# A change to a kernel

A Trainium2 kernel in raw Bass. Each change is traced through the code before it is run; then its result is given, and at the end why.

## The inputs

From the reference program:

~~~python
D_MODEL = 1024
BATCH = 1
SEQ = 128
DEPTH = 1
DEC_BATCH = 1
DEC_SEQ = 128
PAST_LEN = 128
GRID_W = 64
EPS = 1e-6
SSM_WIDTH = D_MODEL // 2
SSM_GROUP = 16
SSM_GROUPS = SSM_WIDTH // SSM_GROUP
SSM_STATE = 64
MLA_HEADS = 8
QK_NOPE = 64
QK_ROPE = 32
V_DIM = 64
Q_RANK = 384
KV_RANK = 256
MLA_WIDTH = MLA_HEADS * V_DIM
MIX_WIDTH = SSM_WIDTH + MLA_WIDTH
IN_WIDTH = SSM_WIDTH + Q_RANK + KV_RANK + QK_ROPE
IN_SPLITS = (SSM_WIDTH, SSM_WIDTH + Q_RANK, SSM_WIDTH + Q_RANK + KV_RANK)
ROPE_BASE = 10000.0
Q_BLOCK = 128
N_KEYS = 128
N_EXPERTS = N_KEYS * N_KEYS
PEER_HEADS = 8
PEER_TOPK = 16
KEY_DIM = 128
TOKEN_BLOCK = 128
kernel_name = "hymba_s5_mla_peer_prefix_dit"
F32 = jnp.float32
~~~

The reference program's inputs, by name, type and shape:

~~~text
x_prompt: float32 [1, 128, 1024]
x_sample: float32 [1, 128, 1024]
c: float32 [1, 1024]
cache_ckv: float32 [1, 1, 128, 256]
cache_krope: float32 [1, 1, 128, 32]
state_ssm: float32 [1, 1, 2, 2, 32, 64]
c_ctx: float32 [1024]
w_mod: float32 [1, 1024, 6144]
b_mod: float32 [1, 6144]
norm1: float32 [1, 1024]
w_in: float32 [1, 1024, 1184]
ssm_lam_re: float32 [1, 2, 32, 64]
ssm_lam_im: float32 [1, 2, 32, 64]
ssm_log_dt: float32 [1, 2, 32]
ssm_b_re: float32 [1, 2, 32, 64, 16]
ssm_b_im: float32 [1, 2, 32, 64, 16]
ssm_c_re: float32 [1, 2, 32, 16, 64]
ssm_c_im: float32 [1, 2, 32, 16, 64]
ssm_d: float32 [1, 512]
w_glu: float32 [1, 512, 512]
q_norm: float32 [1, 384]
w_uq: float32 [1, 384, 768]
kv_norm: float32 [1, 256]
w_uk: float32 [1, 256, 512]
w_uv: float32 [1, 256, 512]
w_out: float32 [1, 1024, 1024]
norm2: float32 [1, 1024]
w_query: float32 [1, 1024, 2048]
sub_keys: float32 [1, 8, 2, 128, 128]
u_table: float32 [1, 16384, 1024]
v_table: float32 [1, 16384, 1024]
final_norm: float32 [1024]
~~~

## The kernel

This version passes the check below. Parts that the changes do not touch are left out, as marked.

~~~python
import math
from contextlib import ExitStack
import numpy as np
import concourse.bass as bass
from concourse import mybir
F32 = mybir.dt.float32
U32 = mybir.dt.uint32
ALU = mybir.AluOpType
ACT = mybir.ActivationFunctionType
AX = mybir.AxisListType
P = 128
G = 2
D = 1024
KD = D // P
# ... lines 15 to 19 left out
NC = SSM // P
STEP = 4
CHUNKS = P // STEP
SL = CHUNKS + 1
POWERS = 10
QR, KVR, ROPE, NOPE, VD = 384, 256, 32, 64, 64
QKV = QR + ROPE + KVR
HEADS = 8
QK = NOPE + ROPE
SCALE = QK ** -0.5
PH, TOPK, NKEYS = 8, 16, 128
HI = PH * 2
PICKS = PH * TOPK
BATCH = 4
NB = PICKS // BATCH
NU = G * NB
DEEP = 12
UNITS = 8
UP = PICKS * G // UNITS
PAGE = 2048
MAGIC = 12582912.0
INV_2PI = 1.0 / (2.0 * math.pi)
C1 = 6.28125
C2 = 2.0 * math.pi - C1
LOW = -3.0e38
TWO_PI = 6.283185
PAGES = [(f"mod0.{k}", (0, 1, 2, 3, 4, 5, 0, 1)[k]) for k in range(8)]
PAGES += [("in_u.0", 2), ("in_u.1", 3), ("qkv.0", 4), ("qkv.1", 5), ("qkv.2", 0), ("mod1.0", 1), ("uq", 6), ("ukv", 7)]
PAGES += [(f"mod1.{k}", 1 + k % 3) for k in range(1, 8)] + [("glu", 3), ("out0.1", 1), ("out0.0", 2)]
PAGES += [("mod2a.0", 15), ("mod2a.1", 8), ("out1.1", 14), ("out1.0", 13), ("mod2a.2", 9), ("mod2a.3", 15), ("query0.0", 8), ("query0.1", 9)]
PAGES += [(f"mod2b.{i}", (15, 3)[i % 2]) for i in range(4)]
PAGES += [("query1.0", 7), ("query1.1", 6), ("query2.0", 1), ("query2.1", 14), ("query3.0", 8), ("query3.1", 9)]
ORDER = {name: n for n, (name, _) in enumerate(PAGES)}
SCORED = [0, 0, 1, 2, 4, 5, 3, 6, 7]
SEARCH = {2: (52, 1), 3: (75, 2)} | {u: (32 * u - 30, 2) for u in range(4, 8)}
def row_plan():
    free = [15, 3, LATE, 4, 5, 2, 13]
    arriving = {15: 0, 42: 15, 71: 6, 72: 7, 84: 1, 85: 14, 90: 8}
    rows, before, uses, queue = [], [], [], [(p, None) for p in free]
    count = {}
    for pick in range(PICKS * G):
        if pick in arriving:
            queue.insert(0, (arriving[pick], None))
        page_, prior = queue.pop(0)
        rows.append(page_)
# ... lines 65 to 76 stand in the diff
def added_rank(pick):
    return sum(p <= pick for p in ADDED)
def bank_plan():
    order = [("mq0", 5), ("xT_0_0", 6), ("xT_0_1", 7), ("xT_1_0", 0), ("xT_1_1", 1), ("mcol", 4), ("W_0_0", 2), ("W_0_1", 3),
             ("W_1_0", 5), ("W_1_1", 4), ("u_0", 6), ("u_1", 7), ("u_2", 2), ("u_3", 3),
             ("W_2_0", 6), ("W_2_1", 7), ("W_3_0", 2), ("W_3_1", 5), ("mq1", 3), ("K", 4), ("cq_0", 6), ("kv_0", 7)]
    five = [1, 2, 6, 7, 0]
    names = ["cqT_0", "ckvT_0", "q_0_0", "q_0_1", "k0", "v0", "qT_0_0", "qT_0_1", "kT_0_0", "kT_0_1",
             "s_0_0", "s_0_1", "pT_0_0", "pT_0_1", "row_g1_0_0", "row_g1_0_1", "at0", "glu0"]
    order += [(n, five[i % 5]) for i, n in enumerate(names)]
    order += [("mix_0_0", 0), ("mix_0_1", 7), ("mq2a", 3), ("mcs", 1), ("mcc", 2), ("glu1", 6), ("cq_1", 4), ("kv_1", 5),
              ("h2T_0_0", 1), ("h2T_0_1", 2), ("mq2b", 3), ("qry_0_0a", 6), ("sc_0_0a", 7), ("qry_0_0b", 1), ("sc_0_0b", 2),
              ("hlast", 7), ("back_0_0", 6), ("back_0_1", 7), ("mix_1_0", 2), ("mix_1_1", 6)]
    four = [7, 4, 5, 3]
    names = ["cqT_1", "ckvT_1", "k1", "v1", "k2", "v2", "q_1_0", "q_1_1", "kT_1_0", "kT_1_1", "kT_2_0", "kT_2_1", "qry_0_1",
             "qT_1_0", "qT_1_1", "sc_0_1", "s_1_0", "s_1_1", "s_1_2", "s_1_3", "pT_1_0", "pT_1_1", "pT_1_2", "pT_1_3", "at1",
             "row_g1_1_0", "row_g1_1_1", "qry_0_2", "h2T_1_0", "sc_0_2", "h2T_1_1", "back_1_0", "back_1_1",
             "qry_1_0", "sc_1_0", "qry_1_1", "sc_1_1", "qry_0_3", "sc_0_3", "qry_1_2", "sc_1_2", "qry_1_3", "sc_1_3",
             "row_g2_0_0", "row_g2_0_1", "row_g2_1_0", "row_g2_1_1"]
    order += [(n, four[i % 4]) for i, n in enumerate(names)]
    order += [(f"acc_{g}_{h}", 2 * g + h) for g in range(G) for h in range(2)]
    plan, uses = {}, [0] * 8
    for name, bank in order:
        uses[bank] += 1
        plan[name] = (bank, uses[bank])
    return plan
VEC = {"sh1": 0, "sc1": 1, "g1": 2, "sh2": 3, "sc2": 4, "g2": 5}
CONSTS = [("ccol", KD * G), ("lam", 3 * DT), ("h0", 4 * DT), ("dcol", NC), ("n1col", KD), ("n2col", KD), ("qncol", 3), ("kvcol", 2),
          ("iota", TOPK), ("chunk", SL), ("ident", P), ("phase", P), ("rope", 2 * ROPE)]
def layer(nc, x_prompt, x_sample, consts_in, powers_in, w_mod01, w_mod2, b_mod, w_in_u, w_in_qkv, bmat, cmat,
          w_glu, w_uq, kv_norm, w_ukv, w_out, w_query, keys, uv_table,
          final_norm, cache_ckv, cache_krope,
          y_prompt, y_sample, new_ckv, new_krope, new_ssm):
    plan = bank_plan()
    ROW, ROW_BEFORE, ROW_USE = row_plan()
    with ExitStack() as ctx:
        def sb(name, shape, dt=F32):
            return ctx.enter_context(nc.sbuf_tensor(name, shape, dt))
        def sem(name):
            return ctx.enter_context(nc.semaphore(name))
        WIN0 = 8 * PAGE
        Y0 = WIN0 + 128 + 4096
        Z0 = Y0 + 2 * DT * 6 * SP_
        TAB0 = Z0 + 2 * 4 * 8 * 2 * SL
        U0 = TAB0 + 2 * DT * SL
# ... lines 122 to 126 left out
        x = sb("x", [P, G, D])
        h = sb("h", [P, G, D])
# ... lines 129 to 165 left out
        dots, gel, wts = part(DEEP), part(DEEP), part(DEEP)
# ... lines 167 to 170 left out
        o = [12 * PAGE + DEEP * P]
# ... lines 172 to 226 left out
                self.vtok = tok[:, v0:v0 + 512 * blocks].rearrange("p (b n) -> p b n", b=blocks)
                self.probs = tok[:, 0:2048] if g else late[:, 0:HEADS * P]
                self.qT = late[:, qt0:kt0].rearrange("p (a n) -> p a n", a=HEADS)
                self.kT = late[:, kt0:kt0 + blocks * HEADS * P].rearrange("p (a b n) -> p a b n", a=HEADS, b=blocks)
                self.prT = late[:, kt0:kt0 + blocks * HEADS * P].rearrange("p (a n) -> p a n", n=P)
                c0 = 3072 if g else k0
                self.cqn = late[:, c0:c0 + QR]
                self.ckvn = late[:, c0 + QR:c0 + QR + blocks * KVR].rearrange("p (b n) -> p b n", b=blocks)
                self.cqT = cqT1[:, :].rearrange("p (k n) -> p k n", k=3) if g else late[:, qt0:qt0 + QR].rearrange("p (k n) -> p k n", k=3)
                self.ckvT = ckvT1 if g else late[:, qt0 + QR:qt0 + QR + KVR].rearrange("p (b k n) -> p b k n", b=1, k=2)
                self.per = 4 if g == 0 else 2
                self.banks = 2 + 2 * g
        att = [Attention(g) for g in range(G)]
        g1b = [late[:, 0:1024], late[:, 3072:4096]]
        tmpB = [late[:, 1024:2048], yb[:, 512:1536]]
        side = modrow[:, 0:3:2, :]
        g2b = late[:, 2048:4096].rearrange("p (g n) -> p g n", g=G)
        fnb, out2 = late[:, 4096:5120], late[:, 5120:6144]
        keys_sb = page(10).rearrange("p (i n) -> p i n", i=HI)
        s_sb = [late[:, 4096 + 512 * u:4608 + 512 * u] if u < 4 else late[:, 512 * (u - 4):512 * (u - 3)] for u in range(UNITS)]
        s2 = page(11)[:, 0:512].rearrange("p (i n) -> p i n", i=4)
        cand = page(11)[:, 512:1024].rearrange("p (a n) -> p a n", a=2)
        cand2 = page(11)[:, 1024:1536].rearrange("p (a n) -> p a n", a=2)
        hot = page(11)[:, 1024:2048]
        diag = page(12)[:, 0:DEEP * P].rearrange("p (k n) -> p k n", k=DEEP)
        root_diag = [diag[:, DEEP - 1, :], cqT1[:, 0:P]]
        def row_of(pick):
            return late[:, 0:PAGE] if ROW[pick] == LATE else page(ROW[pick])
        filled = [sem(f"bank{b}_filled") for b in range(8)]
        emptied = [sem(f"bank{b}_emptied") for b in range(8)]
        landed = {p: sem(f"page{p}_landed") for p in (0, 1, 2, 3, 4, 5, 6, 7, 8, 9, 13, 14, 15)}
        uq_tail_in = sem("uq_tail_in")
        mod_used = sem("mod_used")
        consts_here, powers_in_, x_in, b_in, c_in, brow_in, late_in = (
            sem(n) for n in ("consts_here", "powers_here", "x_in", "b_in", "c_in", "brow_in", "late_in"))
        kvb_in, keys_in, fn_in, cache_in = (sem(n) for n in ("kvb_in", "keys_in", "fn_in", "cache_in"))
        act_step, dve_step, pool_step, pool_set = sem("act_step"), sem("dve_step"), sem("pool_step"), sem("pool_set")
        silu_ready, dt_ready, lrp_ready, mag_ready, arg_ready, sine_ready, coef_used = (
            sem(n) for n in ("silu_ready", "dt_ready", "lrp_ready", "mag_ready", "arg_ready", "sine_ready", "coef_used"))
        angle_ready, tab_ready, xpow_ready, x0_ready, lag0_ready, ypow_ready = (
            sem(n) for n in ("angle_ready", "tab_ready", "xpow_ready", "x0_ready", "lag0_ready", "ypow_ready"))
        sqx_ready, rstdx_ready, xn_ready = sem("sqx_ready"), sem("rstdx_ready"), sem("xn_ready")
        cols_ready = sem("cols_ready")
        sqa_ready, rstda_ready, latent_ready, ckv_ready, krope_ready = (
            sem(n) for n in ("sqa_ready", "rstda_ready", "latent_ready", "ckv_ready", "krope_ready"))
        rad4_ready, dec_ready, bu_ready, bu_used, prod_ready, v_ready, g_ready, qd_ready, qp_ready, last_ready = (
            sem(n) for n in ("rad4_ready", "dec_ready", "bu_ready", "bu_used", "prod_ready", "v_ready", "g_ready",
                             "qd_ready", "qp_ready", "last_ready"))
        sum_ready, out_used, cols2_ready, rootd_ready = (sem(n) for n in ("sum_ready", "out_used", "cols2_ready", "rootd_ready"))
        ut_in, toep_in = ([sem(f"{n}_in{c}") for c in range(NC)] for n in ("ut", "toep"))
        y_ready, ysb_ready, ysh_ready, y_read, yg_ready, ygh_ready, ssm_ready = (
            sem(n) for n in ("y_ready", "ysb_ready", "ysh_ready", "y_read", "yg_ready", "ygh_ready", "ssm_ready"))
        q_ready, k_ready, nb_ready, exp_ready, rr_ready, probs_ready = (
            sem(n) for n in ("q_ready", "k_ready", "nb_ready", "exp_ready", "rr_ready", "probs_ready"))
        g1_ready, sq2_ready, rstd2_ready, h2_ready, g2_ready = (
            sem(n) for n in ("g1_ready", "sq2_ready", "rstd2_ready", "h2_ready", "g2_ready"))
        scores_ready, best_ready, gexp_ready, idx_ready, gates_ready = (
            sem(n) for n in ("scores_ready", "best_ready", "gexp_ready", "idx_ready", "gates_ready"))
        row_landed = {p: sem(f"row{p}_landed") for p in sorted(set(ROW))}
        dots_ready, gel_ready, wts_ready, diag_ready, row_free, row_added = (
            sem(n) for n in ("dots_ready", "gel_ready", "wts_ready", "diag_ready", "row_free", "row_added"))
        sqf_ready, rstdf_ready, y_out_ready, stored = sem("sqf_ready"), sem("rstdf_ready"), sem("y_out_ready"), sem("stored")
        ckv_stored, ssm_stored = sem("ckv_stored"), sem("ssm_stored")
        block = ctx.enter_context(nc.Block())
        def bank(name):
            return psum[:, plan[name][0], :]
        def wait_filled(eng, name):
            b, n = plan[name]
            eng.wait_ge(filled[b], n)
        def wait_emptied(eng, name):
            b, n = plan[name]
            eng.wait_ge(emptied[b], n)
        def empties(ins, name):
            ins.then_inc(emptied[plan[name][0]], 1)
        def page_at(name):
            return PAGES[ORDER[name]][1]
        def weight(name, cols, k):
            return page(page_at(name))[:, 0:k * cols].rearrange("p (k n) -> p k n", k=k)
        def view(u, k):
            return work[u][:, k, :].rearrange("p (a g n) -> p a g n", a=8, g=G)
        def table(u, s, lo, hi):
            return tabs[:, s, 8 * u:8 * u + 8, lo:hi].unsqueeze(2).to_broadcast([P, 8, G, hi - lo])
        def chunks(ap, d):
            return ap[:, :, ::-1] if d else ap
        MOD = [f"mod0.{k}" for k in range(8)] + [f"mod1.{k}" for k in range(8)] + [f"mod2{s}.{i}" for s in "ab" for i in range(4)]
        SRC = {f"mod{q}.{k}": w_mod01[q, k] for q in range(2) for k in range(KD)}
        SRC |= {f"mod2{s}.{i}": w_mod2["ab".index(s), i] for s in "ab" for i in range(4)}
        SRC |= {f"in_u.{i}": w_in_u[:, PAGE * i:PAGE * i + PAGE] for i in range(2)}
        SRC |= {f"qkv.{i}": w_in_qkv[:, 3 * QKV * i:min(3 * i + 3, KD) * QKV] for i in range(3)}
        SRC |= {"uq": w_uq[:, 0:1920], "ukv": w_ukv, "glu": w_glu}
        SRC |= {f"out{n}.{i}": w_out[n][:, PAGE * i:PAGE * i + PAGE] for n in range(2) for i in range(2)}
        SRC |= {f"query{n}.{i}": w_query[n][:, PAGE * i:PAGE * i + PAGE] for n in range(4) for i in range(2)}
        LAST_USE = {"in_u.0": "u_3", "in_u.1": "u_3", "qkv.0": "kv_1", "qkv.1": "kv_1", "qkv.2": "kv_1", "uq": "q_1_1", "ukv": "v2", "glu": "glu1", "out0.1": "mix_1_0", "out1.1": "mix_1_1",
                    "query0.0": "qry_1_0", "query0.1": "qry_1_0",
                    "query1.0": "qry_1_1", "query1.1": "qry_1_1", "query2.0": "qry_1_2", "query2.1": "qry_1_2"}
        @block.sync
        def _(sp):
            def wait_used(name):
                if name in MOD:
                    sp.wait_ge(mod_used, MOD.index(name) + 1)
# ... lines 327 to 389 left out
            sp.dma_start(fnb, final_norm.to_broadcast([P, D])).then_inc(fn_in, 16)
# ... lines 391 to 397 left out
        def _(pe):
# ... lines 399 to 429 left out
            def pair_step(s, i):
                name, j0 = f"mq2{s}", 2 * "ab".index(s)
# ... lines 432 to 704 left out
            def accumulate(pick):
# ... lines 706 to 710 left out
                for half in range(2):
                    mm = pe.matmul(bank(f"acc_{g}_{half}"), diag[:, pick % DEEP, :],
                                   row_of(pick)[:, D + 512 * half:D + 512 * half + 512], start=first, stop=last)
# ... lines 714 to 815 left out
            for pick in range(PICKS * G):
# ... lines 817 to 881 left out
                if pick not in ADDED:
                    accumulate(pick)
        @block.scalar
        def _(act):
# ... lines 886 to 893 left out
            def decays(u):
                act.wait_ge(g_ready, 2 * (u - 1))
                for a in range(8):
                    act.activation(dec[:, u % 2, a, :], ones0[:, :], ACT.Copy, scale=rad4[:, 8 * u + a:8 * u + a + 1]).then_inc(dec_ready, 1)
            def hT_from(g, q):
                wait_filled(act, f"xT_{g}_{q}")
                act.wait_ge(cols_ready, 1)
                for i in range(4):
                    k = 4 * q + i
                    ins = act.activation(hT[:, k, P * g:P * g + P], bank(f"xT_{g}_{q}")[:, P * i:P * i + P], ACT.Identity,
                                         bias=bcol[:, g, k:k + 1], scale=acol[:, g, k:k + 1])
# ... lines 905 to 921 left out
            def latents_scaled(g):
# ... lines 923 to 926 left out
                empties(act.activation(a.cqn, bank(f"cq_{g}")[:, 0:QR], ACT.Copy, scale=rstd_a[:, 2 * g:2 * g + 1]), f"cq_{g}")
                empties(act.activation(a.ckvn[:, g, :], bank(f"kv_{g}")[:, 0:KVR], ACT.Copy,
                                       scale=rstd_a[:, 2 * g + 1:2 * g + 2]), f"kv_{g}")
# ... lines 930 to 932 left out
            def latents_evac(g):
                a = att[g]
                wait_filled(act, f"cqT_{g}")
                for k in range(3):
                    ins = act.activation(a.cqT[:, k, :], bank(f"cqT_{g}")[:, P * k:P * k + P], ACT.Copy, scale=qncol[:, k:k + 1])
# ... lines 938 to 943 left out
                for k in range(2):
                    ins = act.activation(a.ckvT[:, g, k, :], src[:, P * (2 * g + k):P * (2 * g + k) + P], ACT.Copy, scale=kvcol[:, k:k + 1])
# ... lines 946 to 970 left out
            def attention_exp(g, heads=(0, HEADS)):
# ... lines 972 to 974 left out
                for i in range(*heads):
                    q = i // a.per
                    ins = act.activation(a.probs[:, w * i:w * i + w], bank(f"s_{g}_{q}")[:, w * (i % a.per):w * (i % a.per) + w], ACT.Exp,
                                         bias=nb[:, i:i + 1], scale=SCALE, accum_out=rs[:, i:i + 1])
# ... lines 979 to 988 left out
            def gate_evac(g):
# ... lines 990 to 992 left out
                empties(act.activation(th, bank(f"glu{g}").rearrange("p (c t) -> p c t", c=NC), ACT.Tanh, scale=0.5), f"glu{g}")
# ... lines 994 to 997 left out
                evacuate(dst[:, 512 * half:512 * half + 512], bank(f"row_{v}_{g}_{half}"), f"row_{v}_{g}_{half}")
                wait_emptied(act, f"row_{v}_{g}_{half}")
                act.sem_inc(signal, 1)
            def root_spread(g):
                act.wait_ge(rstd2_ready, g + 1)
                act.activation(root_diag[g], ident, ACT.Copy, scale=rstd_2[:, g:g + 1]).then_inc(rootd_ready, 1)
            def normed_evac(g, q):
                wait_filled(act, f"h2T_{g}_{q}")
                act.wait_ge(cols2_ready, 1)
                for i in range(4):
                    k = 4 * q + i
                    ins = act.activation(hT[:, k, P * g:P * g + P], bank(f"h2T_{g}_{q}")[:, P * i:P * i + P], ACT.Identity,
                                         bias=bcol[:, g, k:k + 1], scale=acol[:, g, k:k + 1])
                    if i == 3:
                        empties(ins, f"h2T_{g}_{q}")
            def back_evac(g):
                for q in range(2):
                    evacuate(h[:, g, 512 * q:512 * q + 512], bank(f"back_{g}_{q}"), f"back_{g}_{q}")
                for q in range(2):
                    wait_emptied(act, f"back_{g}_{q}")
                act.sem_inc(h2_ready, 1)
            def query(g, n):
                evacuate(qryT, bank(f"qry_{g}_{n}").rearrange("p (i n) -> p i n", i=4), f"qry_{g}_{n}")
            def scored(g, n):
                evacuate(s_sb[4 * g + n], bank(f"sc_{g}_{n}"), f"sc_{g}_{n}")
                wait_emptied(act, f"sc_{g}_{n}")
                act.sem_inc(scores_ready, 1)
            def first_query(half):
                name, two = f"qry_0_0{'ab'[half]}", slice(2 * half, 2 * half + 2)
                evacuate(qryT[:, two, :], bank(name).rearrange("p (i n) -> p i n", i=4)[:, two, :], name)
            def first_scored(half):
                name, two = f"sc_0_0{'ab'[half]}", slice(256 * half, 256 * half + 256)
                evacuate(s_sb[0][:, two], bank(name)[:, two], name)
                wait_emptied(act, name)
                act.sem_inc(scores_ready, 1)
            def soft_exp(found, lo, n_):
                act.wait_ge(best_ready, found)
                cut_ = gate[:, lo:lo + n_]
                act.activation(cut_, cut_, ACT.Exp).then_inc(gexp_ready, 1)
            def weigh(pick):
                slot = pick % DEEP
                cut_ = slice(slot, slot + 1)
                act.wait_ge(dots_ready, pick + 1)
                act.activation(gel[:, cut_], dots[:, cut_], ACT.Gelu_apprx_tanh).then_inc(gel_ready, 1)
                act.wait_ge(gates_ready, pick // BATCH + 1)
                act.wait_ge(gel_ready, pick + 1)
                if pick - DEEP in ADDED:
                    act.wait_ge(row_added, added_rank(pick - DEEP))
                act.activation(wts[:, cut_], gel[:, cut_], ACT.Copy, scale=gate[:, pick:pick + 1]).then_inc(wts_ready, 1)
                if pick in ADDED:
                    return
                act.wait_ge(wts_ready, pick + 1)
                if pick >= DEEP and pick - DEEP not in ADDED:
                    act.wait_ge(row_free, summed_rank(pick - DEEP))
                act.activation(diag[:, slot, :], ident, ACT.Copy, scale=wts[:, cut_]).then_inc(diag_ready, 1)
            act.wait_ge(consts_here, 16)
            act.activation(dtv, ldt, ACT.Exp).then_inc(dt_ready, 1)
            act.wait_ge(lrp_ready, 1)
            step(act.activation(mag, mag, ACT.Exp))
            act.copy(rad4, mag[:, :, POWERS - 1]).then_inc(mag_ready, 1)
            act.wait_ge(pool_set, 2)
            act.activation(scol[:, :, 0:G], ccol, ACT.Silu).then_inc(silu_ready, 1)
            act.wait_ge(arg_ready, 1)
            act.activation(sang, sang, ACT.Sin, scale=TWO_PI)
            act.activation(cang, cang, ACT.Sin, scale=-TWO_PI, bias=half_pi[:, :]).then_inc(sine_ready, 1)
            act.wait_ge(x_in, 32)
            for g in range(G):
                act.activation(h[:, g, :], x[:, g, :], ACT.Square, accum_out=msx[:, g:g + 1]).then_inc(sqx_ready, 1)
            act.wait_ge(rstdx_ready, 1)
            for g in range(G):
                act.activation(h[:, g, :], x[:, g, :], ACT.Copy, scale=rstd[:, g:g + 1]).then_inc(xn_ready, 1)
            evacuate(modrow[:, 0, :], bank("mq0"), "mq0")
            hT_from(0, 1)
            hT_from(1, 1)
            weights_evac(0)
            weights_evac(1)
            act.wait_ge(c_in, 16)
            for r in range(2):
                act.activation(ypow[:, r, :, 0:6:5, :], cm[:, r, :, :].unsqueeze(2).to_broadcast([P, DT, 2, SP_]), ACT.Copy,
                               scale=1.0 - 2.0 * r).then_inc(lag0_ready, 1)
            act.wait_ge(angle_ready, 1)
            act.activation(tabs[:, 1, :, :], tabs[:, 1, :, :], ACT.Sin, scale=TWO_PI).then_inc(tab_ready, 1)
            input_evac(0)
            act.activation(tabs[:, 0, :, :], tabs[:, 0, :, :], ACT.Sin, scale=-TWO_PI, bias=half_pi[:, :]).then_inc(tab_ready, 1)
            input_evac(1)
            input_evac(2)
            input_evac(3)
            weights_evac(2)
            weights_evac(3)
            kernels_evac()
            decays(2)
            decays(3)
            latent_squares(0)
            latents_scaled(0)
            for c in range(NC):
                act.wait_ge(toep_in[c], 4 * 16)
            y_evac(0)
            y_evac(1)
            latents_evac(0)
            act.wait_ge(ckv_ready, 1)
            act.dma_start(new_ckv, ckv_out).then_inc(ckv_stored, 16)
# ... lines 1099 to 1120 left out
            act.activation(ygh.rearrange("p g c t -> p c g t"), yT, ACT.Copy, scale=0.5).then_inc(ygh_ready, 1)
# ... lines 1122 to 1216 left out
        def _(pool):
# ... lines 1218 to 1228 left out
            step(pool.tensor_tensor(pair_sel.rearrange("p (j g) -> p j g", j=2), ident[:, 0:64].rearrange("p (j c) -> p j c", j=2)[:, :, 0:G],
                                    ident[:, 64:128].rearrange("p (j c) -> p j c", j=2)[:, :, 0:G], ALU.add))
# ... lines 1231 to 1233 left out
            def inverse_root(out, src, width, sem_, count, signal):
                pool.wait_ge(sem_, count)
                for lo, hi, w in width:
                    step(pool.tensor_scalar(src[:, lo:hi], src[:, lo:hi], 1.0 / w, EPS, ALU.mult, ALU.add))
                pool.tensor_tensor(out, src, half_neg[:, 0:src.shape[1]], ALU.pow).then_inc(signal, 1)
            inverse_root(rstd, msx, [(0, 2, D)], sqx_ready, 2, rstdx_ready)
# ... lines 1240 to 1256 left out
            def s5_sums(u):
# ... lines 1258 to 1265 left out
                for r, op in ((0, ALU.add), (1, ALU.subtract)):
                    pool.wait_ge(prod_ready, 4 * u + 2 * r + 2)
                    a, b = (view(u, 2 * r + i)[:, :, :, 1:SL] for i in range(2))
                    pool.tensor_tensor(a, a, b, op).then_inc(v_ready, 1)
            def s5_turns(u):
                for r, (k, tab) in enumerate(((1, 1), (3, 0))):
                    pool.wait_ge(qd_ready, 2 * u + r + 1)
                    pool.tensor_tensor(view(u, k), view(u, k), table(u, tab, 0, SL), ALU.mult).then_inc(qp_ready, 1)
                for r in range(2):
                    pool.wait_ge(qp_ready, 2 * u + 2)
                    pool.tensor_tensor(view(u, r), view(u, r), view(u, 2 + r), ALU.add).then_inc(sum_ready, 1)
            def s5_last(u):
                pool.wait_ge(sum_ready, 2 * u + 2)
                hl = hlast.rearrange("p (d r c j) -> p d r c j", d=2, r=2, c=NC)
                for r in range(2):
                    pool.tensor_copy(hl[:, :, r, u, :], view(u, r)[:, :, 0, CHUNKS].rearrange("p (d j) -> p d j", d=2)).then_inc(last_ready, 1)
            def available(page_, pick):
                if page_ == 15:
                    if pick == 0:
                        pool.wait_ge(mod_used, MOD.index("mod2b.2") + 1)
                    else:
                        wait_filled(pool, "at1")
                elif page_ == LATE:
                    pool.wait_ge(sq2_ready, 1)
                elif page_ == 3:
                    pool.wait_ge(mod_used, MOD.index("mod2b.3") + 1)
                elif page_ in (4, 5):
                    wait_filled(pool, "kv_1")
                elif page_ in (2, 13):
                    pool.wait_ge(out_used, 1 + (2, 13).index(page_))
                elif page_ == 0:
                    wait_filled(pool, "q_1_1")
                elif page_ in (6, 7):
                    wait_filled(pool, "qry_1_1")
                elif page_ in (1, 14):
                    wait_filled(pool, "qry_1_2")
                else:
                    wait_filled(pool, "qry_1_3")
            def gather(pick):
                if pick % BATCH == 0:
                    pool.wait_ge(idx_ready, pick // BATCH + 1)
                if ROW_BEFORE[pick] is None:
                    available(ROW[pick], pick)
                elif ROW_BEFORE[pick] in ADDED:
                    pool.wait_ge(row_added, added_rank(ROW_BEFORE[pick]))
                else:
# ... lines 1312 to 1317 stand in the diff
                    s5_sums(u + 1)
                if u == 2:
                    inverse_root(rstd_a[:, 0:2], ms_a[:, 0:2], [(0, 1, QR), (1, 2, KVR)], sqa_ready, 2, rstda_ready)
                s5_turns(u)
                s5_last(u)
            pool.wait_ge(latent_ready, 1)
            pool.wait_ge(kvb_in, 16)
            pool.tensor_tensor(ckv_out, att[0].ckvn[:, 0, :], kvb, ALU.mult).then_inc(ckv_ready, 1)
# ... lines 1326 to 1331 stand in the diff
                    inverse_root(rstd_2[:, 1:2], ms_2[:, 1:2], [(0, 1, D)], sq2_ready, 2, rstd2_ready)
                if pick == 4 * (NB + 8):
                    inverse_root(rstd_f[:, 0:1], ms_f[:, 0:1], [(0, 1, D)], sqf_ready, 1, rstdf_ready)
            inverse_root(rstd_f[:, 1:2], ms_f[:, 1:2], [(0, 1, D)], sqf_ready, 2, rstdf_ready)
        @block.vector
        def _(dve):
            n = [0]
            def step(ins):
                n[0] += 1
                ins.then_inc(dve_step, 1)
                dve.wait_ge(dve_step, n[0])
            def tt(out, a, b, op):
                step(dve.tensor_tensor(out, a, b, op))
            def by_power(v):
                return v.unsqueeze(2).to_broadcast([P, DT, POWERS])
            dve.wait_ge(consts_here, 16)
            dve.wait_ge(dt_ready, 1)
            tt(lr, lre, dtv, ALU.mult)
            dve.wait_ge(powers_in_, 16)
            dve.tensor_tensor(mag, powers, by_power(lr), ALU.mult).then_inc(lrp_ready, 1)
            tt(turns, lim, dtv, ALU.mult)
            step(dve.tensor_scalar(kturn, turns, INV_2PI, MAGIC, ALU.mult, ALU.add))
            step(dve.tensor_scalar(kturn, kturn, MAGIC, None, ALU.subtract))
            step(dve.scalar_tensor_tensor(turns, kturn, -C1, turns, ALU.mult, ALU.add))
            step(dve.scalar_tensor_tensor(turns, kturn, -C2, turns, ALU.mult, ALU.add))
            step(dve.tensor_scalar(turns, turns, INV_2PI, None, ALU.mult))
            def wrap(s, c, ready):
                step(dve.tensor_scalar(c, s, MAGIC, MAGIC, ALU.add, ALU.subtract))
                tt(s, s, c, ALU.subtract)
                dve.scalar_tensor_tensor(c, s, -1.0, s, ALU.mult, ALU.max).then_inc(ready, 1)
            tt(sang, powers, by_power(turns), ALU.mult)
            wrap(sang, cang, arg_ready)
            tt(t0, lre, lre, ALU.mult)
            tt(t1, lim, lim, ALU.mult)
            tt(t0, t0, t1, ALU.add)
            step(dve.reciprocal(rden, t0))
            dve.wait_ge(sine_ready, 1)
            dve.wait_ge(mag_ready, 1)
            tt(cang, cang, mag, ALU.mult)
            tt(sang, sang, mag, ALU.mult)
            step(dve.tensor_scalar(am1, cang[:, :, 8], -1.0, None, ALU.add))
            tt(t0, am1, lre, ALU.mult)
            tt(t1, sang[:, :, 8], lim, ALU.mult)
            tt(t0, t0, t1, ALU.add)
            tt(fre, t0, rden, ALU.mult)
# ... lines 1377 to 1388 left out
            tt(cim, cim, ct, ALU.add)
# ... lines 1390 to 1398 left out
            for r, op in ((0, ALU.subtract), (1, ALU.add)):
# ... lines 1400 to 1409 left out
            step(dve.tensor_scalar(c_, s_, MAGIC, MAGIC, ALU.add, ALU.subtract))
            wait_filled(dve, "mcol")
            mc = bank("mcol").rearrange("p (q j c) -> p c q j", q=4, j=4)
            for half in range(2):
                ks = slice(4 * half, 4 * half + 4)
                step(dve.scalar_tensor_tensor(acol[:, :, ks], mc[:, 0:G, :, 2 + half], 1.0,
                                              n1col[:, ks].unsqueeze(1).to_broadcast([P, G, 4]), ALU.add, ALU.mult))
# ... lines 1417 to 1420 left out
            for g in range(G):
                for k in range(4):
                    ins = dve.tensor_scalar(hT[:, k, P * g:P * g + P], bank(f"xT_{g}_0")[:, P * k:P * k + P],
                                            acol[:, g, k:k + 1], bcol[:, g, k:k + 1], ALU.mult, ALU.add)
# ... lines 1425 to 1449 left out
            def s5_scans(u):
# ... lines 1451 to 1454 left out
                for r in range(2):
                    dve.wait_ge(v_ready, 2 * u + r + 1)
                    dve.tensor_tensor_scan(work[u][:, 2 * r + 1, :], dec[:, u % 2, :, :].rearrange("p a n -> p (a n)"),
                                           work[u][:, 2 * r, :], 0.0, ALU.mult, ALU.add).then_inc(g_ready, 1)
# ... lines 1459 to 1465 left out
            def skip(c):
                dve.wait_ge(ysh_ready, c + 1)
                for g in range(G):
                    ins = dve.scalar_tensor_tensor(yT[:, c, g, :].rearrange("p (n s) -> p n s", s=STEP),
                                                   us[:, ::-1, c, CHUNKS * g:CHUNKS * g + CHUNKS].rearrange("p s n -> p n s"), dcol[:, c:c + 1],
                                                   psum[:, 4 + c % 2, 256 + P * g:256 + P * g + P].rearrange("p (n s) -> p n s", s=STEP),
                                                   ALU.mult, ALU.add)
                ins.then_inc(y_read, 1)
            def gated(g):
                dve.wait_ge(ygh_ready, 1)
                wait_emptied(dve, f"glu{g}")
                dve.scalar_tensor_tensor(ygh[:, 1, :, :] if g else mixT[:, 0:4, 0:P], th, 1.0, ygh[:, g, :, :],
                                         ALU.add, ALU.mult).then_inc(ssm_ready, 1)
# ... lines 1479 to 1493 left out
            def residual(g, half):
                name, cut_ = f"mix_{g}_{half}", slice(512 * half, 512 * half + 512)
                dve.wait_ge(g1_ready, 2 * g + 2)
                wait_filled(dve, name)
                empties(dve.tensor_tensor(tmpB[g][:, cut_], bank(name), g1b[g][:, cut_], ALU.mult), name)
                wait_emptied(dve, name)
                tt(x[:, g, cut_], x[:, g, cut_], tmpB[g][:, cut_], ALU.add)
            def norm_columns():
# ... lines 1502 to 1505 left out
                for half in range(2):
                    ks = slice(4 * half, 4 * half + 4)
                    step(dve.tensor_copy(bcol[:, :, ks], sc[:, 0:G, :, 2 + half]))
                    step(dve.scalar_tensor_tensor(acol[:, :, ks], sc[:, 0:G, :, half], 1.0, bcol[:, :, ks], ALU.add, ALU.add))
# ... lines 1510 to 1514 left out
            def normed_first():
                wait_filled(dve, "h2T_0_0")
                for k in range(4):
                    ins = dve.tensor_scalar(hT[:, k, 0:P], bank("h2T_0_0")[:, P * k:P * k + P], acol[:, 0, k:k + 1], bcol[:, 0, k:k + 1],
                                            ALU.mult, ALU.add)
                    if k == 3:
                        empties(ins, "h2T_0_0")
            def square_sum(g):
                dve.tensor_tensor_reduce(out=tmpB[g], in0=x[:, g, :], in1=x[:, g, :], scale=1.0, scalar=0.0,
                                         op0=ALU.mult, op1=ALU.add, accum_out=ms_2[:, g:g + 1]).then_inc(sq2_ready, 1)
                dve.wait_ge(sq2_ready, g + 1)
            def rotary(dst, src, tmp, heads, tail):
# ... lines 1527 to 1533 left out
                tail(dve.tensor_tensor(dst, tmp[:, 0], tmp[:, 1], ALU.add))
# ... lines 1535 to 1540 left out
            def tables_first(u, heads):
                dve.wait_ge(scores_ready, heads[1] if u == 0 else SCORED.index(u) + 1)
# ... lines 1543 to 1545 left out
            def tables_second(heads):
# ... lines 1547 to 1552 left out
                step(dve.tensor_tensor(cand[:, lo:hi].rearrange("p a (i j) -> p a i j", i=TOPK),
                                       pair[:, :, 0, :].unsqueeze(3).to_broadcast(wide),
                                       pair[:, :, 1, :].unsqueeze(2).to_broadcast(wide), ALU.add))
# ... lines 1556 to 1576 left out
            def top8(rows, spare, out_v, out_i, first_):
                for r, row in enumerate(rows):
                    last = dve.max(out_v[:, r, first_:first_ + 8], row)
                step(last)
                for r, row in enumerate(rows):
                    last = dve.max_index(out_i[:, r, first_:first_ + 8], out_v[:, r, first_:first_ + 8], row)
                    if first_ == 0:
                        last = dve.match_replace(spare[:, r, :], out_v[:, r, 0:8], row, LOW)
# ... lines 1585 to 1587 left out
            def number(u, heads=(0, 2), ranks=(0, TOPK)):
# ... lines 1589 to 1597 left out
                for a in range(lo, hi):
# ... lines 1599 to 1602 left out
                    step(dve.tensor_reduce(numbers[:, a, :, 0:m], spot, AX.X, ALU.add))
                ids = idx[:, UP * u:UP * u + UP].rearrange("p (a n) -> p a n", a=2)[:, lo:hi, first_:end]
                step(dve.scalar_tensor_tensor(ids, numbers[:, lo:hi, 0, 0:m], float(NKEYS), numbers[:, lo:hi, 1, 0:m], ALU.mult, ALU.add))
                dve.sem_inc(idx_ready, (hi - lo) * m // BATCH)
            def normalise(u, part_, heads=(0, 2)):
# ... lines 1608 to 1610 left out
                step(dve.tensor_reduce(ssum[:, 0:n_], g_, AX.X, ALU.add))
# ... lines 1612 to 1614 left out
            def product(pick):
                slot, row = pick % DEEP, row_of(pick)
# ... lines 1617 to 1619 left out
                dve.tensor_tensor_reduce(out=row[:, 0:D], in0=row[:, 0:D], in1=h[:, pick // PICKS, :],
                                         scale=1.0, scalar=0.0, op0=ALU.mult, op1=ALU.add,
                                         accum_out=dots[:, slot:slot + 1]).then_inc(dots_ready, 1)
            def add_row(pick):
                rank = added_rank(pick)
                dve.wait_ge(wts_ready, pick + 1)
                row = row_of(pick)[:, D:2 * D].rearrange("p (a n) -> p a n", a=2)
                weight_ = wts[:, pick % DEEP:pick % DEEP + 1]
                if rank == 1:
                    ins = dve.tensor_scalar(side, row, weight_, None, ALU.mult)
                else:
                    dve.wait_ge(row_added, rank - 1)
                    ins = dve.scalar_tensor_tensor(side, row, weight_, side, ALU.mult, ALU.add)
                ins.then_inc(row_added, 1)
            def add_experts(g):
                dve.wait_ge(g2_ready, 2 * g + 2)
                for half in range(2):
                    name, cut_ = f"acc_{g}_{half}", slice(512 * half, 512 * half + 512)
                    wait_filled(dve, name)
                    if g == 0:
                        dve.wait_ge(row_added, len(ADDED))
                        empties(dve.tensor_tensor(out2[:, cut_], bank(name), side[:, half, :], ALU.add), name)
                        wait_emptied(dve, name)
                        tt(out2[:, cut_], out2[:, cut_], g2b[:, g, cut_], ALU.mult)
                    else:
                        empties(dve.tensor_tensor(out2[:, cut_], bank(name), g2b[:, g, cut_], ALU.mult), name)
                        wait_emptied(dve, name)
                    tt(x[:, g, cut_], x[:, g, cut_], out2[:, cut_], ALU.add)
                dve.tensor_tensor_reduce(out=out2, in0=x[:, g, :], in1=x[:, g, :], scale=1.0, scalar=0.0,
                                         op0=ALU.mult, op1=ALU.add, accum_out=ms_f[:, g:g + 1]).then_inc(sqf_ready, 1)
                dve.wait_ge(sqf_ready, g + 1)
            def finish_group(g):
                dve.wait_ge(rstdf_ready, g + 1)
                dve.wait_ge(fn_in, 16)
                dve.scalar_tensor_tensor(h[:, g, :], x[:, g, :], rstd_f[:, g:g + 1], fnb,
                                         ALU.mult, ALU.mult).then_inc(y_out_ready, 1)
            s5_products(0)
            for u in range(NC):
                if u + 1 < NC:
                    s5_products(u + 1)
                s5_scans(u)
                s5_turns(u)
            for c in range(3):
                skip(c)
            softmax_max(0)
            softmax_sum(0)
            probs_scaled(0)
            skip(3)
            gated(0)
            norm_columns()
            residual(0, 0)
            residual(0, 1)
            square_sum(0)
            gated(1)
            normed_first()
            tables_first(0, (0, 1))
            tables_second((0, 1))
            pairs_first((0, 1))
            number(0, (0, 1), (0, 8))
            pairs_second(0, (0, 1))
            number(0, (0, 1), (8, TOPK))
# ... lines 1681 to 1687 stand in the diff
                elif pick == 4:
                    dve.wait_ge(krope_ready, 2)
                    rotary(krope[:, 2:3, :], krope[:, 2:3, :], krt, 1, lambda ins: ins.then_inc(krope_ready, 1))
                elif pick in (5, 6, 7):
                    search(0, 2 + pick)
                elif pick == 9:
                    normalise(0, 1, (1, 2))
                elif pick == 11:
                    sample_queries()
                elif pick in (20, 21, 22, 23):
                    search(1, pick - 20)
                elif pick == 24:
                    softmax_max(1)
                elif pick == 25:
                    search(1, 4)
                elif pick == 26:
                    normalise(1, 2, (0, 1))
                elif pick in (27, 29, 31, 33, 35):
                    search(1, 5 + (pick - 27) // 2)
                elif pick == 30:
                    softmax_sum(1)
                    probs_scaled(1)
                elif pick == 38:
                    normalise(1, 3, (1, 2))
                elif pick == 42:
                    residual(1, 0)
                elif pick == 44:
                    residual(1, 1)
                    square_sum(1)
                elif pick == PICKS + 23:
                    add_experts(0)
                elif pick == PICKS + 51:
                    finish_group(0)
                for u, (first_, every) in SEARCH.items():
                    at_, left = divmod(pick - first_, every)
                    if left == 0 and 0 <= at_ < 10:
                        search(u, at_)
                    elif pick == first_ + 9 * every + 2:
                        normalise(u, u + 2)
            add_experts(1)
            finish_group(1)
def rope_tables(tokens=P, grid=64, base=10000.0):
    half = ROPE // 2
    inv = (1.0 / (np.float32(base) ** (np.arange(0, half, 2, dtype=np.float32) / np.float32(half)))).astype(np.float32)
    row = (np.arange(tokens) // grid).astype(np.float32)[:, None] * inv
    col = (np.arange(tokens) % grid).astype(np.float32)[:, None] * inv
    ang = np.concatenate([row, row, col, col], axis=-1)
# ... lines 1735 to 1765 left out
def kernel(**inputs):
# ... lines 1767 to 1802 left out
    outs = {"y_prompt": (P, D), "y_sample": (P, D), "new_ckv": (P, KVR), "new_krope": (P, ROPE), "new_ssm": (2 * 2 * TILES, P)}
# ... lines 1804 to 1808 left out
    return (r["y_prompt"].reshape(1, P, D), r["y_sample"].reshape(1, P, D), r["new_ckv"].reshape(1, 1, P, KVR),
            r["new_krope"].reshape(1, 1, P, ROPE), r["new_ssm"].reshape(1, 1, 2, 2, SG, SN))
~~~

## The check

Each version is built for the chip and then run in the instruction-level simulator with its race detector on. The run must end, and the outputs must be finite and agree with the reference within bounds. A version can fail by a data race, a semaphore race, a deadlock, NaN or inf, wrong values, a read of memory that it has not written, or a refusal by the build. The simulator fills memory that was never written with NaN and refuses most reads of bytes that still belong to an earlier tile. The race detector takes semaphore waits and drains, with what follows from them, as order. Queue order serves between TensorE's matmuls and transposes, except in the row-tile case below; on another engine it does not order a compute instruction's write after an earlier compute instruction's read, whatever the distance. It also counts as data races, when nothing orders them, two engines on one PSUM bank and 32-partition quadrant, reads included; two matmuls from different row tiles of one tiling mode into one bank and quadrant; and two Pool instructions in which different Q7 cores both read or both write the same 16 partitions, the cores being counted from each operand's start partition. A wait on an engine's compute instruction covers its earlier compute instructions. Most reads of SBUF or PSUM bytes last written under another tensor's name are refused, padding included.

## Change 1, to the kernel above

~~~diff
--- before.py
+++ after.py
@@ -65,12 +65,13 @@
         before.append(prior)
         count[page_] = count.get(page_, 0) + 1
         uses.append(count[page_])
-        if pick - 2 in ADDED:
+        if pick - 2 in ADDED and pick - 2 not in BY_POOL:
             queue.append((rows[pick - 2], pick - 2))
-        if pick and pick not in ADDED and not (page_ == LATE and pick > 2):
+        if pick and (pick not in ADDED or pick in BY_POOL) and not (page_ == LATE and pick > 2):
             queue.append((page_, pick))
     return rows, before, uses
-ADDED = [pick for pick in range(96) if pick % 4 == 1 and not 16 < pick < 40]
+BY_POOL = [17, 21, 25, 29, 33, 37]
+ADDED = [pick for pick in range(96) if pick % 4 == 1]
 LATE = 16
 def summed_rank(pick):
     return pick + 1 - added_rank(pick)
@@ -1312,6 +1313,12 @@
                     pool.wait_ge(row_free, summed_rank(ROW_BEFORE[pick]))
                 pool.indirect_dma_start(row_of(pick), None, uv_table,
                                         bass.IndirectOffsetOnAxis(ap=idx[:, pick:pick + 1], axis=0)).then_inc(row_landed[ROW[pick]], 16)
+            def add_row(pick):
+                rank = added_rank(pick)
+                pool.wait_ge(wts_ready, pick + 1)
+                pool.wait_ge(row_added, rank - 1)
+                row = row_of(pick)[:, D:2 * D].rearrange("p (a n) -> p a n", a=2)
+                pool.scalar_tensor_tensor(side, row, wts[:, pick % DEEP:pick % DEEP + 1], side, ALU.mult, ALU.add).then_inc(row_added, 1)
             s5_sums(0)
             for u in range(NC):
                 if u + 1 < NC:
@@ -1326,6 +1333,8 @@
             inverse_root(rstd_2[:, 0:1], ms_2[:, 0:1], [(0, 1, D)], sq2_ready, 1, rstd2_ready)
             for pick in range(PICKS * G):
                 gather(pick)
+                if pick - 6 in BY_POOL:
+                    add_row(pick - 6)
                 if pick == 3:
                     inverse_root(rstd_a[:, 2:4], ms_a[:, 2:4], [(0, 1, QR), (1, 2, KVR)], sqa_ready, 4, rstda_ready)
                 if pick == 51:
@@ -1681,7 +1690,7 @@
             normalise(0, 0, (0, 1))
             for pick in range(PICKS * G):
                 product(pick)
-                if pick - 2 in ADDED:
+                if pick - 2 in ADDED and pick - 2 not in BY_POOL:
                     add_row(pick - 2)
                 if pick in (1, 2):
                     search(0, 4 + pick)
~~~

### Trace

1. The hunks in order.
 - Hunk 1, `row_plan`: the two `queue.append` conditions gain `BY_POOL`. A pick in `BY_POOL` returns its page at its own turn, not two picks later. This touches `ROW`, `ROW_BEFORE`, `ROW_USE`.
 - Hunk 1, constants: `BY_POOL = [17, 21, 25, 29, 33, 37]`. `ADDED` now holds every pick of the form 4k+1 below 96, so 24 picks instead of 18. This touches `added_rank`, `summed_rank`, `len(ADDED)` and every `in ADDED` test.
 - Hunk 2: a Pool `add_row(pick)` that waits on `wts_ready` and `row_added`, reads the row's second half and `wts`, and reads and writes `side`.
 - Hunk 3: the Pool loop calls `add_row(pick - 6)` after `gather(pick)`.
 - Hunk 4: the Vector loop skips `add_row` for picks in `BY_POOL`.

2. Hunk 1, the queue by hand. Start: 15, 3, LATE, 4, 5, 2, 13.
 - Pick 0 pops 15, and `if pick and ...` does not return it.
 - Pick 1 pops 3 (in `ADDED`, held). Pick 2 pops LATE and returns it, since `pick > 2` is false.
 - Pick 3 pops 4 and appends (3, 1) and (4, 3). Queue: 5, 2, 13, LATE, 3, 4.
 - Pick 4 pops 5 and returns it. Pick 5 pops 2 (held). Pick 6 pops 13 and returns it. Queue: LATE, 3, 4, 5, 13.
 - Pick 7 pops LATE, which leaves circulation, and appends (2, 5). Queue: 3, 4, 5, 13, 2.
 - Pick 8 pops 3 and returns it. Pick 9 pops 4 (held). Pick 10 pops 5 and returns it. Pick 11 pops 13, then appends (4, 9) and (13, 11). Queue: 2, 3, 5, 4, 13.
 - Pick 12 pops 2 and returns it. Pick 13 pops 3 (held). Pick 14 pops 5 and returns it. Queue: 4, 13, 2, 5.
 - Pick 15 has page 0 inserted at the front and pops it, then appends (3, 13) and (0, 15). Queue: 4, 13, 2, 5, 3, 0.
 - Pick 16 pops 4 and returns it. Queue: 13, 2, 5, 3, 0, 4.
 - Pick 17 pops 13. It is in `BY_POOL`, so (13, 17) is appended at once. Queue: 2, 5, 3, 0, 4, 13.

3. Six pages circulate here. Pick 18 pops 2, 19 pops 5, 20 pops 3, 21 pops 0, 22 pops 4, and each returns its page at once. Pick 19 does not append 17 a second time, because of `pick - 2 not in BY_POOL`. Pick 23 pops (13, 17). So `ROW[23] = 13` and `ROW_BEFORE[23] = 17`. In the old plan pick 17 was not in `ADDED` and also returned at its own turn, so the page assignment here is the same. What changes is which semaphore frees the page.

4. Which wait does `gather(23)` take? `elif ROW_BEFORE[pick] in ADDED: pool.wait_ge(row_added, added_rank(ROW_BEFORE[pick]))`. Pick 17 is now in `ADDED`, and the members up to 17 are 1, 5, 9, 13, 17, so the wait is `row_added >= 5`. Before the change it was a `row_free` wait, met by TensorE.

5. Who raises `row_added` to 5? The Vector engine's `add_row` runs for 1, 5, 9 and 13 at picks 3, 7, 11 and 15, giving 4. At Vector pick 19, `pick - 2 in ADDED and pick - 2 not in BY_POOL` is false for 17, so nothing is added. The next Vector adder is pick 41, at loop index 43, and it first waits `row_added >= rank - 1`. The rank of 41 is 11, so that wait is for 10. The fifth increment can come only from Pool's `add_row(17)`.

6. Where does Pool issue that? The loop body is `gather(pick)`, then `if pick - 6 in BY_POOL: add_row(pick - 6)`. For 17 that is index 23, after `gather(23)`. Pool's stream therefore holds `wait_ge(row_added, 5)` ahead of the only instruction that brings it to 5. An engine goes through its own stream in order, so the wait never passes. Could Pool miss the wait at an earlier index? Indices 18 to 22 give `pick - 6` of 12 to 16, none in `BY_POOL`. The cycle is real on every schedule.

7. Does the stall reach the rest? `product(23)` on the Vector engine needs row 23; its wait lines are left out, but the gather is never issued. Pool's output work, including `rstdf_ready` through the later `inverse_root`, follows in the same stuck stream, and `finish_group` waits on `rstdf_ready`. The run cannot end.

8. Is Pool able to reach index 23? `gather(20)` waits `idx_ready >= 6`. The Vector searches at picks 1, 2, 5, 6 and 7 supply later indices, and none depends on row 23. The old kernel reached these picks under the same page plan. Waits up to 22 that concern `ADDED` name only 1, 5, 9 and 13, all served by the Vector engine: `gather(8)` takes page 3 after pick 1 and waits for 1, and `gather(12)` takes page 2 after pick 5 and waits for 2. `gather(16)` takes page 4 after 9 (wait 3), and `gather(20)` takes page 3 after 13 (wait 4), with that add at Vector index 15. These all pass.

9. Hunk 2 operands. `side` is `modrow[:, 0:3:2, :]`, and `row` is viewed as two halves of 512, matching shapes in SBUF; nothing touches PSUM, which Pool cannot reach. `wts[:, slot]` is a [P, 1] scalar. The Trainium skill does not say whether Pool takes a `scalar_tensor_tensor`, so a refusal by the build stays possible but unsupported. The chain on `side` is ordered by `wait_ge(row_added, rank - 1)`: rank 5 waits for 4 from the Vector engine, and rank 11 there waits for Pool's 10. That closes the question of a race on `side`.

10. Reuse of `wts` slots: slot 5 belongs to picks 17 and 29. `weigh(29)` has `if pick - DEEP in ADDED: act.wait_ge(row_added, added_rank(pick - DEEP))`, which waits for 5 before overwriting, so there is no race. TensorE skips `accumulate(17)` through `if pick not in ADDED`, and ACT returns before `diag` for it. `summed_rank` counts the same set, so `row_free` counts agree. `add_experts(0)` waits for `len(ADDED)` = 24, consistent with 18 Vector and 6 Pool increments.

11. The same collision recurs for 21: its page 0 is taken again at pick 27, whose gather precedes `add_row(21)` at index 27. The first one met is at 23. The forecast is a hang: Pool waits at `gather(23)` for `row_added` to reach 5, while its own later `add_row(17)` is the sole source. No certain fault comes before it; the one open point is whether the build accepts the new Pool instruction.

Verdict before the run: it deadlocks (chance of passing: 2 in 100).

### Result

The version was refused by the build.

~~~text
ValueError: I-5418: Engine Pool is invalid for TensorScalarPtr instruction. Must be DVE. A scalar_tensor_tensor runs only on the Vector engine (DVE), and the compiler refuses the program. Use nc.vector.scalar_tensor_tensor
  line 1816, in kernel: layer(nc, **aps)
  line 1217, in layer: @block.gpsimd
  line 1337, in _: add_row(pick - 6)
  line 1321, in add_row: pool.scalar_tensor_tensor(side, row, wts[:, pick % DEEP:pick % DEEP + 1], side, ALU.mult, ALU.add).then_inc(row_added, 1)
~~~

## Trying a fix

The build stopped at the point that step 9 left open. `pool.scalar_tensor_tensor` in hunk 2 is a TensorScalarPtr instruction, valid only on DVE. Line 1337 is the first call, `add_row(17)` at index 23. Pool does run `tensor_tensor`, broadcast operands included, as `s5_turns` shows. A repair can multiply the row's second half in place by the broadcast weight, wait through `step`, then add it into `side`. That half is free: `product` writes only `row[:, 0:D]`, and TensorE skips the pick. The refusal hid the hang of steps 4 to 6, so it must go too: `gather(23)` waits for `row_added` 5 ahead of `add_row(17)`. With six pages circulating, no Pool-added row's page returns sooner than six picks later, so adding before `gather(pick)` suffices.

~~~diff
--- before.py
+++ after.py
@@ -1319,5 +1319,7 @@
                 pool.wait_ge(row_added, rank - 1)
                 row = row_of(pick)[:, D:2 * D].rearrange("p (a n) -> p a n", a=2)
-                pool.scalar_tensor_tensor(side, row, wts[:, pick % DEEP:pick % DEEP + 1], side, ALU.mult, ALU.add).then_inc(row_added, 1)
+                flat = row_of(pick)[:, D:2 * D]
+                step(pool.tensor_tensor(flat, flat, wts[:, pick % DEEP:pick % DEEP + 1].to_broadcast([P, D]), ALU.mult))
+                pool.tensor_tensor(side, side, row, ALU.add).then_inc(row_added, 1)
             s5_sums(0)
             for u in range(NC):
@@ -1333,7 +1335,7 @@
             inverse_root(rstd_2[:, 0:1], ms_2[:, 0:1], [(0, 1, D)], sq2_ready, 1, rstd2_ready)
             for pick in range(PICKS * G):
-                gather(pick)
                 if pick - 6 in BY_POOL:
                     add_row(pick - 6)
+                gather(pick)
                 if pick == 3:
                     inverse_root(rstd_a[:, 2:4], ms_a[:, 2:4], [(0, 1, QR), (1, 2, KVR)], sqa_ready, 4, rstda_ready)
~~~

Pool now issues only `tensor_tensor`, and each add precedes the gather that may wait for it. `wts_ready` orders the row's landing and product before Pool's access; `row_added` follows the last use of row and weight, and chains both engines on `side`. Before `gather(43)` Pool waits for weight 37, which should need no later row. The risks are that wait, if left-out Scalar work ties it to a later row, and the broadcast of a [P, 1] slice. A pass is likely. Chance of passing: 85 in 100.

The patched version passed the check.

The run confirms that the build accepts both Pool `tensor_tensor` instructions and that the run ends; the patched version was not run on a chip. It cures the refusal and keeps the six adds on Pool. It gives up the single fused instruction, and `gather(43)` now waits behind `add_row(37)`, although page reuse after pick 37 comes only at 44. The reordering was not tested alone. The try's "Pool now issues only `tensor_tensor`" holds for `add_row` alone, since Pool also issues `tensor_scalar`, `tensor_copy` and DMAs. The Pool `step` helper and the wait lines of `product`, on which the try's ordering rests, are in left-out lines. The forecast named left-out Scalar work only as a risk.

## Why change 1 failed

An instruction must be legal on the engine that issues it, and the build settles this before any wait is evaluated; the rule comes from the build's own message. Before the change, every printed `scalar_tensor_tensor` went through `dve`.

The second fault, found in the trace but never run, has its own rule: a wait in an engine's stream cannot be met by an increment that stands later in the same stream. Before the change the page of pick 17 came back through `row_free`, which is counted by `summed_rank` over the picks that TensorE accumulates; the increment itself is in left-out lines.

On a chip. The build refuses this version, so no program exists and nothing reaches a chip.

The trace in hindsight. Step 9 is the deciding step. It met the line that the build refuses and left a refusal "possible but unsupported"; step 11 then ranked the hang first, though a refusal precedes any hang. Its sentence "No certain fault comes before it" is false, and so is the verdict that the version deadlocks. The printed code gave a strong hint, not a proof: every earlier `scalar_tensor_tensor` is on `dve`, while the printed Pool arithmetic uses `tensor_tensor` and two-immediate `tensor_scalar`.

The cycle of steps 4 to 6 holds on recount: 1, 5, 9, 13, 17 give rank 5, and pick 23 takes page 13 after 17. No run showed the hang, since the build refused the failing version and the patched version adds before the gather.

The waits that step 8 lists for picks 8, 12, 16 and 20 also hold: their pages come after 1, 5, 9 and 13, with `row_added` waits of 1 to 4.

To carry over. When a change moves an instruction to an engine on which the kernel has not issued it so far, settle its legality there before tracing waits, because the build refuses an illegal one before any hang can occur; a `scalar_tensor_tensor` is Vector-only.
